# A change to a kernel

A Trainium2 kernel in raw Bass. Each change is traced through the code before it is run; then its result is given, and at the end why.

## The inputs

From the reference program:

~~~python
D_MODEL = 2048
BATCH = 1
SEQ = 256
DEPTH = 1
D_MIX = D_MODEL
HG_DK = 128
HG_DV = 128
HG_WIDTH = D_MIX // 2
HG_HEADS = HG_WIDTH // HG_DV
HG_QK = HG_HEADS * HG_DK
GDN_DK = 128
GDN_DV = 128
GDN_WIDTH = D_MIX - HG_WIDTH
GDN_HEADS = GDN_WIDTH // GDN_DV
GDN_QK = GDN_HEADS * GDN_DK
CONV_K = 4
CHUNK = 64
D_FF = 4 * D_MODEL
N_MOD = 6
EPS = 1e-6
HG_COLS = 2 * HG_QK + 2 * HG_WIDTH
GDN_CONV_CH = 2 * GDN_QK + GDN_WIDTH
GDN_COLS = GDN_CONV_CH + GDN_WIDTH + 2 * GDN_HEADS
IN_COLS = HG_COLS + GDN_COLS
MEM_LEN = 256
HEAD_DIM = 64
A_WIDTH = 3 * D_MODEL // 8
A_HEADS = A_WIDTH // HEAD_DIM
A_PATTERNS = ((128, 1), (512, 4), (2048, 16))
B_WIDTH = D_MODEL // 4
B_HEADS = B_WIDTH // HEAD_DIM
BLOCK_Q = 128
C_HEADS = 4
C_VW = 3 * D_MODEL // 8
C_DV = C_VW // C_HEADS
C_DK = C_DV // 2
C_KW = C_HEADS * C_DK
C_GATE_RANK = 16
C_GATE_TAU = 16.0
C_CHUNK = 64
MIX_WIDTH = A_WIDTH + B_WIDTH + C_VW
PROJ_WIDTH = sum(PROJ_SPLITS)
CROSS_HEADS = 4
CROSS_DH = 128
CONV_W = 3
def setup_inputs(seed=0):
    out = dict(first_inputs(seed))
    for name, value in second_inputs(seed + 1).items():
        if name != "x":
            out[name + "_2"] = value
    return out
def setup_inputs(seed=0):
    import zlib
    import numpy as np
    out = dict(_drawn_inputs(seed))
    spreads = {}
    factors = {'post_mix_norm': 2.737,
     'pre_ffn_norm': 2.821,
     'post_ffn_norm': 2.968,
     'hg_norm': 3.543,
     'gdn_norm': 4.416,
     'mem_norm_2': 7.797,
     'f_bias_2': 64.0,
     'c_gate_b_2': 4.271,
     'c_norm_2': 3.324,
     'norm_cross_2': 8.0,
     'conv_b_2': 36.177,
     'norm_ffn_2': 8.0}
    for name, (base, spread) in spreads.items():
        noise = np.random.default_rng([zlib.crc32(name.encode()), seed]).standard_normal(out[name].shape)
        drawn = base * np.exp(spread * noise) if base else spread * noise
        out[name] = __import__('jax').numpy.asarray(drawn.astype(out[name].dtype))
    for name, factor in factors.items():
        out[name] = (out[name] * factor).astype(out[name].dtype)
    return out
~~~

## The kernel

This version passes the check below. Parts that the changes do not touch are left out, as marked.

~~~python
import numpy as np
import concourse.bass as bass
from concourse import mybir
from contextlib import ExitStack
F32 = mybir.dt.float32
F32R = mybir.dt.float32r
U8 = mybir.dt.uint8
ALU = mybir.AluOpType
ACT = mybir.ActivationFunctionType
AX = mybir.AxisListType.X
ds = bass.ds
D, T = 2048, 256
KT = D // 128
TT = T // 128
CH = 128
H1, DH = 8, 128
GRP = H1 * DH
INC = 8 * GRP + 2 * H1
DFF = 4 * D
EPS = 1e-6
# ... lines 21 to 27 left out
UW = 1024
RAWN, SPN = 4, 4
# ... lines 30 to 32 left out
def mod_loads(half_row, pair, *positions):
    return {j: (half_row, pair + n) for n, j in enumerate(positions)}
# ... lines 35 to 38 left out
        self.ada, self.phase, self.mid = ada, phase, mid
# ... lines 40 to 46 left out
    u, n, done, signals = 0, len(first_loads), [1] * 4, [1] * 4
    rel = {m: ("first", x[1] + 1) if x[0] == "w" else ("mod", mod_sums[x]) for m, x in enumerate(first_loads)}
    prev = dict(end=dict(u=None, done=list(done), banks=4, width=UW, out=first_out, col=first_out[2]))
    ada = 0
# ... lines 51 to 84 left out
    tail.at = dict(u=u, n=n, ada=ada, done=list(done), signals=list(signals), prev=prev["end"])
# ... lines 86 to 102 left out
    count = (d <= 128).astype(int) + (d % 4 == 0) + (d % 16 == 0)
# ... lines 104 to 111 left out
def block_pair(nc, a, out, stop=None):
    with ExitStack() as ctx:
        sems = {}
        def S(name):
            if name not in sems:
                sems[name] = ctx.enter_context(nc.semaphore(name))
            return sems[name]
        def psb(name, shape, dt=F32):
# ... lines 120 to 126 left out
        MOD = psb("modulation", [128, 4, D])
        CF = psb("tables", [128, 6, 128])
# ... lines 129 to 132 left out
        SM = psb("small", [128, 256])
# ... lines 134 to 138 left out
        IDENT, ONES, UPPER, AFTER, NEG_T, CAUSAL = (CF[:, j, :] for j in range(6))
        LT = [("lhs_high", [128, KT, T], F32R), ("lhs_low", [128, KT, T], F32R)]
        LH, LL, P = region(*LT, ("proj", [128, TT, INC], F32))
# ... lines 142 to 146 left out
        LH2, LL2, X, Y, L2H, L2L, NAT, VEC = region(
            ("lhs2_high", [128, KT, T], F32R), ("lhs2_low", [128, KT, T], F32R),
            ("x2_rows", [128, TT, D], F32), ("y_rows", [128, TT, D], F32),
            ("hid_high", [128, 8, T], F32R), ("hid_low", [128, 8, T], F32R), ("hid_rows", [128, TT, UW], F32),
            ("vec", [128, D], F32))
# ... lines 152 to 157 left out
        PS = ctx.enter_context(nc.psum_tensor("banks", [128, 8, 512], F32))
        NARROW1 = 2 * H1
        GROUPS = [(0, 6), (6, 4), (10, 4), (14, 2)]
        FIRST_LOADS = []
        for q, (k0, nk) in enumerate(GROUPS):
# ... lines 163 to 181 left out
        first = (LH, LL)
        second = (LH2, LL2)
        hid = (L2H, L2L)
        def whole(name, out_kind, tensor, cols, lhs=second, kn=KT, hooks0=None):
            chunks = []
            for c0 in range(0, cols, UW):
                w = min(UW, cols - c0)
                chunks.append(ck(name, 0, c0, kn, w, lhs, (out_kind, tensor, c0, 0), phase=hooks0 if c0 == 0 else None))
            return chunks
        def in1(j, phase=None, ada=None, col0=0):
            return ck("w_in", 0, j * UW + col0, KT, UW - col0, first, ("copy", P, j * UW + col0, 0), phase=phase, ada=ada)
        def up1(c, step=0, phase=None, ada=None):
            return ck("w_ff1", 0, c * UW, KT, UW, second, ("relu", NAT, 0, 0), col_step=step * UW, phase=phase, ada=ada)
        def down1(c, step=0, phase=None, ada=(None, None)):
            return [ck("w_ff2", c * UW, h * UW, 8, UW, hid, ("add", Y, h * UW, 0), row_step=step * UW,
                       phase=phase if h == 0 else "none", ada=ada[h]) for h in range(2)]
# ... lines 198 to 203 left out
        def down2(c, step=0, phase=None):
            kn = min(8, (DFF2 - c * UW) // 128)
            return [ck("w_down_2", c * UW, h * UW, kn, UW, hid, ("add", X, h * UW, 0), row_step=step * UW,
                       phase=phase if h == 0 else "none") for h in range(2)]
# ... lines 208 to 210 left out
        for n, j in enumerate((6, 7, 0, 1, 2, 3)):
            for x in ((1, 2, 3, 5, 7), (1, 2, 3, 5, 6, 7))[n >= 4]:
                in_ada.setdefault(j, {})[x] = divmod(sum(len(y) for y in in_ada.values()), 8)
        segs = [(1, [in1(5, "conv0", None, 512), in1(6, "conv1", in_ada[6]), in1(7, "conv2", in_ada[7])] +
# ... lines 215 to 225 stand in the diff
            "kv": [(1, whole("w_ckv_2", "copy", KV, 2 * XH * XD, lhs=(LL2, MEML), hooks0="norm_mem"))],
            "cq": [(1, whole("w_cq_2", "copy", QX, XH * XD, hooks0="norm_cross"))],
            "co": [(1, whole("w_co_2", "add", X, D, kn=4, hooks0="cross"))],
            "ffn2": [(1, up2(0, phases=("norm_ffn2", None))), (1, up2(1, phases=("hid2", None))),
                     (4, down2(0, 1, "hid_wait") + up2(2, 1, ("hid2", None))),
                     ],
        }
# ... lines 233 to 238 stand in the diff
            SLOT_OF[id(c)] = slot_no
            slot_no += c.kn
        for n, c in enumerate(stages["mix2"][0][1]):
            c.tiles = OUT_TILES[n // 2]
        for name, part in stages.items():
# ... lines 244 to 251 left out
        RELEASE, TAIL = number(segs, FIRST_LOADS, DVE_SUMS, ("copy", P, 4 * UW, 0))
        round_of, r = {}, 0
# ... lines 254 to 258 left out
        def sp_chunk(sp, c, i):
            n = c.at["n"]
            def load(dst, src):
                nonlocal n
                if n >= RAWN:
                    kind, value = RELEASE[n - RAWN]
# ... lines 265 to 345 left out
        def out_banks(c, i, kinds):
            p = c.at["prev"]
            if p is None or p["out"][0] not in kinds:
                return
            q = c.step["prev"] if i is not None else p
            for b in range(p["banks"]):
                h, t = divmod(b, 2)
                count = val(p["done"][b], c.ddone[b], i)
                last = b == p["banks"] - 1 and p["u"] is not None
                unit = val(p["u"], c.du, i) if last else None
                yield (b, t, h, min(512, p["width"] - 512 * h), count, (S("unit_used"), unit) if last else
                       (S(f"bank_done{b}"), DONE_BUT_LAST(c, b, i)), val(p["col"], q["col"] - p["col"], i))
# ... lines 358 to 360 left out
        def act_evac(act, c, i):
            for b, t, h, w, count, (sem, value), col in out_banks(c, i, ("copy", "relu")):
                kind, dst = c.at["prev"]["out"][0:2]
                act.wait_ge(sem, value)
                lo = col + 512 * h
# ... lines 366 to 372 stand in the diff
                dve.tensor_tensor(o, o, PS[:, b, 0:w], ALU.add).then_inc(S(f"bank_free{b}"), 1)
            for b, t, h, w, count, _, _ in out_banks(c, i, ("relu",)):
                dve.wait_ge(S(f"bank_free{b}"), count)
                o = NAT[:, t, 512 * h:512 * h + w]
                dve.tensor_tensor(o, o, o, ALU.mult).then_inc(S("hid_squared"), 1)
        def pe_round(pe, r, rows, kt0, nk, i=None, step=0, f0=0):
            if r >= 4:
                pe.wait_ge(S("round_free"), val(r - 3, step, i))
            bank = PS[:, 4 + r % 4, :].rearrange("p (k t) -> p k t", k=2)
            for k in range(nk):
                for t in range(TT):
                    c0 = f0 + (kt0 + k) * 128
                    tr = nc.tensor.transpose(bank[:, k, 128 * t:128 * t + 128], rows[:, t, c0:c0 + 128], IDENT)
            tr.then_inc(S("round_ready"), 1)
        def act_round(act, r, lh, kt0, nk, i=None, step=0):
            act.wait_ge(S("round_ready"), val(r + 1, step, i))
            act.activation(lh[:, kt0:kt0 + nk, :].rearrange("p k t -> p (k t)"), PS[:, 4 + r % 4, 0:nk * T],
                           ACT.Copy).then_inc(S("round_high"), 1)
        HIGHS = {}
        def dve_round(dve, r, lh, ll, kt0, nk, nhigh, i=None, step=0, hstep=0):
            dve.wait_ge(S("round_high"), val(nhigh, hstep, i))
            dve.tensor_tensor(ll[:, kt0:kt0 + nk, :].rearrange("p k t -> p (k t)"), PS[:, 4 + r % 4, 0:nk * T],
# ... lines 395 to 416 stand in the diff
                self.eng = eng
            def __call__(self, ins):
                Chain.n += 1
                ins.then_inc(S("vector_step"), 1)
# ... lines 421 to 447 stand in the diff
        def row_vector(name, cols=D):
            return a[name].rearrange("(o n) -> o n", o=1).to_broadcast([128, cols])
        COND = COLS[:, 112:128]
# ... lines 451 to 664 left out
            def run(self, unit):
                while self.at is not None and self.at <= unit:
                    step = next(self.program, "end")
                    assert step is None or step == "end" or step > self.at
                    self.at = None if step == "end" else self.at + 1 if step is None else step
# ... lines 670 to 680 left out
            def wait(self, eng, name, count):
                eng.wait_ge(S(f"decay_{name}"), count + (0 if self.first else self.TOTAL[name]))
# ... lines 683 to 809 left out
        def cols(x, c0, n=GRP):
# ... lines 811 to 820 left out
        def bank_cols(b0, nb):
            return PS[:, b0:b0 + nb, :].rearrange("p b n -> p (b n)")
# ... lines 823 to 860 left out
        def pe_mix1(pe):
# ... lines 862 to 943 left out
            def heads(o, a_, b_, start=True, stop=True):
# ... lines 945 to 949 left out
            heads(0, XT[:, 0, :], RHS[:, 0, :]).then_inc(S("z_ready"), 1)
            pe.wait_ge(S("z_copied"), 1)
            heads(1, K21, Z[:, 0, :]).then_inc(S("c21_ready"), 1)
            pe.wait_ge(S("rhs_made"), 3)
            heads(0, XT[:, 1, :], RHS[:, 1, :]).then_inc(S("z_ready"), 1)
            heads(1, QKG[:, 0, :], Z[:, 0, :]).then_inc(S("gdn_out"), 1)
            pe.wait_ge(S("z_copied"), 2)
            for h in range(H1):
                hs = slice(128 * h, 128 * h + 128)
# ... lines 959 to 965 stand in the diff
                act.activation(MOD[:, comp, :], bank_cols(4 * comp, 4), ACT.Copy).then_inc(S("mod_copied"), 1)
            act.wait_ge(S("hg_turned"), 1)
            act.activation(LB[:, 2, :], bank_cols(4, 4), ACT.Sigmoid).then_inc(S("hg_gated"), 1)
# ... lines 969 to 1033 left out
        ADA_IN = 4 * KT
# ... lines 1035 to 1181 left out
        def with_narrow1(n, fns):
# ... lines 1183 to 1197 left out
            else:
                pe[0] = lambda pe: pe_narrow_turn(pe, 0, NARROW1)
                pe[3] = lambda pe: pe.wait_ge(S("narrow_taken"), 1)
                dve[0] = lambda dve: dve_narrow_take(dve, 0, P[:, :, 8 * GRP:8 * GRP + NARROW1], NARROW1, 0)
            return dict(pe=pe, act=act, dve=dve)
# ... lines 1203 to 1214 stand in the diff
        def dve_norm_rows(dve, link, name, dst, src, w, shift=None):
            for t in range(TT):
                dve_rstd(dve, name, t)
                for c0, c1 in ((0, D),) if t < TT - 1 else ((0, D // 2), (D // 2, D)):
                    last = dve.scalar_tensor_tensor(out=dst[:, t, c0:c1], in0=src[:, t, c0:c1], scalar=rstd(name, t),
                                                    in1=w[:, c0:c1], op0=ALU.mult, op1=ALU.mult)
                    if shift is not None:
                        link(last)
                        last = dve.tensor_tensor(dst[:, t, c0:c1], dst[:, t, c0:c1], shift[:, c0:c1], ALU.add)
                    if t == TT - 1:
                        last.then_inc(S("h_ready"), 1)
        def pool_norm_ffn1(pool):
# ... lines 1227 to 1229 left out
            pool.wait_ge(S("round_ready"), round_of["mix1"] + 8)
            pool.dma_start(X[:, :, :], a["x"].rearrange("(t p) d -> p t d", p=128)).then_inc(S("x2_in"), 16)
            pool.dma_start(VEC[:, :], row_vector("post_mix_norm")).then_inc(S("vecs_in"), 16)
# ... lines 1233 to 1267 stand in the diff
                    base, step = HID[id(c)], 4 if i is not None else 0
                    if j == 0:
                        pe.wait_ge(S("hid_squared"), val(4 * base + 4, 4 if i is not None else 0, i))
                    pe_round(pe, round_of["hid1"] + 4 * base + j, NAT, 2 * j, 2, i, step)
                return f
            def act_j(j):
                def f(act, c, i):
                    act_round(act, round_of["hid1"] + 4 * HID[id(c)] + j, L2H, 2 * j, 2, i, 4 if i is not None else 0)
                return f
            def dve_j(j):
                def f(dve, c, i):
                    r = 4 * HID[id(c)] + j
                    st = 4 if i is not None else 0
                    dve_round(dve, round_of["hid1"] + r, L2H, L2L, 2 * j, 2, nhigh_of["hid1"] + r + 1, i, st, st)
                return f
            return dict(pe=[pe_j(j) for j in range(4)], act=[act_j(j) for j in range(4)], dve=[dve_j(j) for j in range(4)])
        HID, AT = {}, {}
# ... lines 1285 to 1311 left out
        def dve_y_whole(dve, name):
            for b in range(4):
                dve.wait_ge(S(f"bank_free{b}"), AT[name]["done"][b])
        def pool_norm_in2(pool):
            pool.wait_ge(S("h_ready"), 2)
            pool.dma_start(VEC[:, :], row_vector("post_ffn_norm")).then_inc(S("vecs_in"), 16)
            pool.wait_ge(S("round_ready"), round_of["hid1_last"] + 4)
            pool.dma_start(VEC2, row_vector("norm_mix_2")).then_inc(S("vecs_in"), 16)
            pool_rstd(pool, "post_ffn")
            pool_rstd(pool, "mix_in")
            pool.wait_ge(S("rstd_ready"), MEANS_BEFORE["mix_in"] + TT)
# ... lines 1323 to 1345 stand in the diff
        FL = 3 * NA + 3 * BH * HD
# ... lines 1347 to 1350 left out
        LBF = LB[:, :, :].rearrange("p j n -> p (j n)")
# ... lines 1352 to 1358 left out
        MAXES, SUMS = SM[:, 32:48], SM[:, 48:64]
        BPS = (4, 6, 7, 5)
        MEMR = LBF[:, 0:4096].rearrange("p (t d) -> p t d", t=TT)
# ... lines 1362 to 1401 left out
        def pe_mix2(pe):
# ... lines 1403 to 1431 left out
            def value(h):
# ... lines 1433 to 1442 left out
            def attention(first_head, heads):
                for n in range(heads + 4):
                    if n < heads:
                        score(first_head + n)
                    if 2 <= n < heads + 2:
                        turn(first_head + n - 2)
# ... lines 1449 to 1463 stand in the diff
                                 start=True, stop=True).then_inc(S("distances_ready"), 1)
# ... lines 1465 to 1555 left out
        def act_mix2(act):
# ... lines 1557 to 1565 left out
            def expo(h):
                act.wait_ge(S("maxed"), h + 1)
                for t, (c0, c1) in enumerate(((0, 128), (128, 384))):
                    m = 2 * (h % 8) + t
                    last = act.activation(ER[:, h % 3, c0:c1], ER[:, h % 3, c0:c1], ACT.Exp, bias=MAXES[:, m:m + 1],
                                          accum_out=SUMS[:, m:m + 1])
# ... lines 1572 to 1577 left out
            def attention(first_head, heads):
                for n in range(heads + 2):
                    if n >= 2:
                        ptcopy(first_head + n - 2)
                    if n < heads:
# ... lines 1583 to 1593 stand in the diff
            qk_copy(0)
            yield 20
# ... lines 1596 to 1644 left out
            for b in range(4):
                act.wait_ge(S(f"bank_free{b}"), AT["w_out_ab"]["done"][b])
            for t in range(TT):
                act.activation(P2[:, t, RC:RC + 768], P2[:, t, RC:RC + 768], ACT.Silu).then_inc(S("gla_gate"), 1)
# ... lines 1649 to 1658 stand in the diff
        def log_sigmoid_args(dve, link, x, neg, ab):
            link(dve.tensor_scalar(neg, x, -1.0, None, ALU.mult))
            link(dve.tensor_tensor(ab, x, neg, ALU.max))
        def dve_mix2(dve):
# ... lines 1663 to 1694 left out
            def attention(first_head, heads):
                for n in range(heads + 4):
                    if n >= 4:
                        output(first_head + n - 4)
                    if n < heads:
# ... lines 1700 to 1706 stand in the diff
            yield from attention(0, AH)
# ... lines 1708 to 1798 left out
        def pool_norm_mem(pool):
            pool_rstd(pool, "mem")
            pool.wait_ge(S("unit_used"), AT["norm_mem"]["u"])
            pool.dma_start(VEC2, row_vector("norm_cross_2")).then_inc(S("vecs_in"), 16)
            pool_rstd(pool, "cross_in")
        def act_norm_mem(act):
            act_split(act, "norm_mem", LL2)
# ... lines 1806 to 1812 stand in the diff
            dve_y_whole(dve, "norm_mem")
            dve_rows_ready(dve)
            dve.wait_ge(S("vecs_in"), 80)
            dve_norm_rows(dve, link, "cross_in", Y, X, VEC2)
# ... lines 1817 to 1823 stand in the diff
        XQT = YF[:, 0:1024].rearrange("p (h t) -> p h t", h=XH)
# ... lines 1825 to 1919 left out
        def pool_norm_ffn2(pool):
            pool.wait_ge(S("h_ready"), 6)
            pool.dma_start(VEC[:, :], row_vector("norm_ffn_2")).then_inc(S("vecs_in"), 16)
# ... lines 1923 to 1940 stand in the diff
            HID[id(c)] = n
        waits2 = [c for _, cs in segs for c in cs if c.phase == "hid_wait" and c.w is a["w_down_2"]]
# ... lines 1943 to 1945 left out
        def hid2_step(j, nk, last_j=7):
# ... lines 1947 to 1952 left out
            def act_f(act, c=None, i=None):
# ... lines 1954 to 1956 left out
                dst, func, done = ((GT, ACT.Silu, "gate_silu"), (L2H, ACT.Copy, "hid_high2"))[j % 2]
# ... lines 1958 to 1992 left out
                    dve.tensor_tensor(g, g, bank[:, 0:nk, :], ALU.mult).then_inc(S("round_free"), 1)
# ... lines 1994 to 2001 left out
        steps = [hid2_step(j, 2) for j in range(8)]
# ... lines 2003 to 2005 left out
        hid2 = dict(pe=spread(0), act=spread(1), dve=spread(2))
        last_steps = [hid2_step(j, 2 if j < 2 else 1, 3) for j in range(4)]
        def all_of(n):
            def f(eng):
                for s in last_steps:
                    s[n](eng)
# ... lines 2012 to 2016 left out
        def wait_hidden(pe, c, i):
            if c.w is a["w_ff2"]:
                wait_hid(pe, c, i)
# ... lines 2020 to 2053 stand in the diff
            lane = Lane(MIX2[which](eng))
            def run(c, j, i):
                fns = PHASES.get(c.phase, {}).get(which, [])
                if 0 <= j < len(fns) and fns[j]:
                    fns[j](eng, *(() if c.phase not in TURNED and c.phase != "hid_wait" else (c, i)))
                if id(c) in SLOT_OF and SLOT_OF[id(c)] + j >= 0:
                    lane.run(SLOT_OF[id(c)] + j)
                elif c.phase == "norm_mem":
                    assert lane.at is None
            return run
        def stream(chunk_fn, eng, *more):
            for iters, chunks in segs:
# ... lines 2066 to 2068 left out
                else:
                    with eng.Fori(0, iters) as i:
                        for c in chunks:
                            chunk_fn(eng, c, i, *more)
        block = ctx.enter_context(nc.Block())
        @block.sync
# ... lines 2075 to 2080 stand in the diff
            stream(act_chunk, act, hooks_for("act", act), act_evac)
            act_end(act)
# ... lines 2083 to 2116 left out
        add(name, array if name in _WHOLE else array[0])
# ... lines 2118 to 2127 left out
~~~

## The check

Each version is built for the chip and then run in the instruction-level simulator with its race detector on. The run must end, and the outputs must be finite and agree with the reference within bounds. A version can fail by a data race, a semaphore race, a deadlock, NaN or inf, wrong values, a read of memory that it has not written, or a refusal by the build. The simulator fills memory that was never written with NaN and refuses most reads of bytes that still belong to an earlier tile. The race detector takes semaphore waits and drains, with what follows from them, as order. Queue order serves between TensorE's matmuls and transposes, except in the row-tile case below; on another engine it does not order a compute instruction's write after an earlier compute instruction's read, whatever the distance. It also counts as data races, when nothing orders them, two engines on one PSUM bank and 32-partition quadrant, reads included; two matmuls from different row tiles of one tiling mode into one bank and quadrant; and two Pool instructions in which different Q7 cores both read or both write the same 16 partitions, the cores being counted from each operand's start partition. A wait on an engine's compute instruction covers its earlier compute instructions. Most reads of SBUF or PSUM bytes last written under another tensor's name are refused, padding included.

## Change 1, to the kernel above

~~~diff
--- before.py
+++ after.py
@@ -215,11 +215,11 @@
                  [in1(j, None, in_ada[j]) for j in range(4)])]
         in_segs = len(segs)
         stages = {
-            "mix1": [(1, whole("w_out", "copy", Y, D, hooks0="mix1"))],
-            "ffn1": [(1, [up1(0, phase="norm_ffn1", ada=mod_loads(6, 4, 1, 3, 5, 7))]), (1, [up1(1, phase="hid1")]),
+            "mix1": [(1, whole("w_out", "post", Y, D, hooks0="mix1"))],
+            "ffn1": [(1, [up1(0, phase="norm_ffn1", ada=mod_loads(6, 4, 1, 3, 5, 7))]), (1, [up1(1, phase="hid1", ada=mod_loads(7, 0, 0, 1, 2, 3))]),
                      (6, down1(0, 1, "hid_wait") + [up1(2, 1, "hid1")]),
-                     (1, down1(6, phase="hid_wait", ada=(mod_loads(7, 0, 1, 3), mod_loads(7, 2, 1, 3)))),
-                     (1, down1(7, phase="hid1_last", ada=(mod_loads(7, 4, 1, 3), mod_loads(7, 6, 1, 3))))],
+                     (1, down1(6, phase="hid_wait", ada=(mod_loads(7, 4, 1, 3), mod_loads(7, 6, 1, 3)))),
+                     (1, down1(7, phase="hid1_last"))],
             "in2": [(1, whole("w_in_2", "copy", P2, INC2 - 8, hooks0="norm_in2"))],
             "mix2": [(1, [ck("w_out_2", r0, h * UW, kn, UW, (P2R, P2R), ("add", X, h * UW, 0), phase=ph if h == 0 else None)
                           for r0, kn, ph in ((0, 10, "w_out_ab"), (1280, 6, "w_out_c")) for h in range(2)])],
@@ -233,6 +233,9 @@
         stages["ffn2"][2] = (3, down2(0, 1, "hid_wait") + up2(2, 1, ("hid2", None)))
         stages["ffn2"] += [(1, down2(3, phase="hid_wait") + up2(5, 0, ("hid2", None))),
                            (1, down2(4, phase="hid_wait")), (1, down2(5, phase="hid2_last"))]
+        stages["ffn1"][-1][1][1].phase = "ffn1_tail"
+        stages["co"][0][1][1].phase = "co_tail"
+        stages["ffn2"][-1][1][1].phase = "ffn2_tail"
         OUT_TILES = [256 * k for k in range(6)] + [2304 + 256 * k for k in range(4)], [1536, 1792, 3328, 3584, 3848, 4104]
         SLOT_OF, slot_no = {}, 0
         for c in stages["in2"][0][1] + stages["mix2"][0][1]:
@@ -366,7 +369,15 @@
                 o = dst[:, t, lo:lo + w] if isinstance(lo, int) else dst[:, t, ds(lo, w)]
                 act.activation(o, PS[:, b, 0:w], ACT.Relu if kind == "relu" else ACT.Copy).then_inc(
                     S(f"bank_free{b}"), 1)
+            for b, t, h, w, count, (sem, value), col in out_banks(c, i, ("post",)):
+                act.wait_ge(sem, value)
+                act_square(act, "post_mix", b + 4 * (col // UW), PS[:, b, 0:w], PARTS["post_mix"][:, t, col // 512 + h:col // 512 + h + 1])
         def dve_evac(dve, c, i):
+            for b, t, h, w, count, (sem, value), col in out_banks(c, i, ("post",)):
+                dve.wait_ge(sem, value)
+                dve.wait_ge(S("squares_summed"), SQUARES_BEFORE["post_mix"] + b + 4 * (col // UW) + 1)
+                dve.tensor_tensor(Y[:, t, col + 512 * h:col + 512 * h + w], PS[:, b, 0:w],
+                                  MOD[:, 0, col + 512 * h:col + 512 * h + w], ALU.mult).then_inc(S(f"bank_free{b}"), 1)
             for b, t, h, w, count, (sem, value), col in out_banks(c, i, ("add",)):
                 dve.wait_ge(sem, value)
                 o = c.at["prev"]["out"][1][:, t, col + 512 * h:col + 512 * h + w]
@@ -395,22 +406,34 @@
                               lh[:, kt0:kt0 + nk, :].rearrange("p k t -> p (k t)").bitcast(F32),
                               ALU.subtract).then_inc(S("round_free"), 1)
         nhigh_of = {nm: r - 20 for nm, r in round_of.items()}
-        def pe_split(pe, name, rows, nk=KT, ready=None):
-            halves = ready and ready[0] is S("h_ready") and ready[1] > 1
+        def pe_split(pe, name, rows, nk=KT, ready=None, first=0, wait=True):
             if ready:
-                pe.wait_ge(ready[0], ready[1] - 1 if halves else ready[1])
+                pe.wait_ge(*ready)
             r0 = round_of[name]
-            for j in range(0, nk, 2):
-                if halves and j == nk // 2:
-                    pe.wait_ge(*ready)
-                pe_round(pe, r0 + j // 2, rows, j, min(2, nk - j))
-            pe.wait_ge(S("round_free"), r0 + (nk + 1) // 2)
-        def act_split(act, name, lh, nk=KT):
-            for j in range(0, nk, 2):
-                act_round(act, round_of[name] + j // 2, lh, j, min(2, nk - j))
-        def dve_split(dve, name, lh, ll, nk=KT):
-            for j in range(0, nk, 2):
-                dve_round(dve, round_of[name] + j // 2, lh, ll, j, min(2, nk - j), nhigh_of[name] + j // 2 + 1)
+            for j in range(first, first + nk, 2):
+                pe_round(pe, r0 + j // 2, rows, j, 2)
+            if wait:
+                pe.wait_ge(S("round_free"), r0 + (first + nk) // 2)
+        def tile_waits(name, *steps):
+            def wait(k):
+                def f(pe):
+                    pe.wait_ge(S("round_free"), round_of[name] + k // 2 + 1)
+                return f
+            def both(f, g):
+                def run(pe):
+                    f(pe)
+                    g(pe)
+                return run
+            fns = [wait(k) if k % 2 == 0 else None for k in range(KT)]
+            for k, f in steps:
+                fns[k] = both(f, fns[k]) if fns[k] else f
+            return fns
+        def act_split(act, name, lh, nk=KT, first=0):
+            for j in range(first, first + nk, 2):
+                act_round(act, round_of[name] + j // 2, lh, j, 2)
+        def dve_split(dve, name, lh, ll, nk=KT, first=0):
+            for j in range(first, first + nk, 2):
+                dve_round(dve, round_of[name] + j // 2, lh, ll, j, 2, nhigh_of[name] + j // 2 + 1)
         class Chain:
             n = 0
             def __init__(self, eng):
@@ -421,27 +444,65 @@
                 self.eng.wait_ge(S("vector_step"), Chain.n)
         NORMS = ["norm_in", "hg_heads", "gdn_heads", "post_mix", "pre_ffn", "post_ffn", "mix_in", "gla_heads", "mem",
                  "cross_in", "ffn2_in", "final"]
-        def act_squares(act, name, rows, n=D):
-            m, q = NORMS.index(name), NSQ.index(name)
-            for t in range(TT):
-                act.wait_ge(S("rows_ready"), 2 * q - 1 + t)
-                sq = act.activation(PS[:, 4:8, :].rearrange("p b n -> p (b n)"), rows[:, t, :], ACT.Square,
-                                    accum_out=SM[:, 2 * m + t:2 * m + t + 1])
-                sq.then_inc(S("squares_summed"), 1)
-                act.wait_ge(S("squares_summed"), 2 * q + t + 1)
         NSQ = [n for n in NORMS if not n.endswith("heads")]
+        JOINT = ("post_mix", "post_ffn", "ffn2_in", "final")
+        SQUARES = dict(post_mix=8, pre_ffn=4, post_ffn=6, mix_in=4, ffn2_in=6, final=6)
+        PARTS = {n: SM[:, c0:c0 + TT * m].rearrange("p (t j) -> p t j", t=TT) for n, c0, m in (
+            ("post_mix", 64, 4), ("pre_ffn", 72, 2), ("post_ffn", 76, 3), ("mix_in", 82, 2), ("ffn2_in", 64, 3), ("final", 70, 3))}
+        def before(counts):
+            return {n: sum(counts(x) for x in NORMS[:m]) for m, n in enumerate(NORMS)}
+        SQUARES_BEFORE = before(lambda n: SQUARES.get(n, TT) if n in NSQ else 0)
+        ROWS_BEFORE = before(lambda n: dict(pre_ffn=4, mix_in=4, mem=TT, cross_in=TT).get(n, 0))
+        MEANS_BEFORE = before(lambda n: 1 if n.endswith("heads") or n in JOINT else TT)
+        JUNK = PS[:, 4:8, :].rearrange("p b n -> p (b n)")
         def rstd(name, t):
             m = NORMS.index(name)
             return SM[:, 2 * m + t:2 * m + t + 1]
-        MEANS_BEFORE = {n: sum(1 if x.endswith("heads") else TT for x in NORMS[:m]) for m, n in enumerate(NORMS)}
+        def act_square(act, name, n, src, total):
+            act.activation(JUNK[:, 0:src.shape[1]], src, ACT.Square, accum_out=total).then_inc(S("squares_summed"), 1)
+            act.wait_ge(S("squares_summed"), SQUARES_BEFORE[name] + n + 1)
+        def act_squares(act, name, rows):
+            for t in range(TT):
+                act.wait_ge(S("rows_ready"), ROWS_BEFORE[name] + t + 1)
+                act_square(act, name, t, rows[:, t, :], rstd(name, t))
+        def act_squares_first_half(act, name, rows, c):
+            for t in range(TT):
+                for b in (t, 2 + t):
+                    act.wait_ge(S(f"bank_free{b}"), c.at["done"][b])
+                act_square(act, name, t, rows[:, t, 0:UW], PARTS[name][:, t, 0:1])
+        def act_squares_last_half(act, name, rows, done):
+            for b in range(4):
+                h, t = divmod(b, 2)
+                act.wait_ge(S(f"bank_free{b}"), done[b])
+                act_square(act, name, TT + b, rows[:, t, UW + 512 * h:UW + 512 * h + 512], PARTS[name][:, t, 1 + h:2 + h])
+        def act_squares_pieces(act, name, rows):
+            for n in range(4):
+                t, h = divmod(n, 2)
+                act.wait_ge(S("rows_ready"), ROWS_BEFORE[name] + n + 1)
+                act_square(act, name, n, rows[:, t, UW * h:UW * h + UW], PARTS[name][:, t, h:h + 1])
         def dve_rstd(dve, name, t=None, stat=None, n=D):
             if stat is None:
-                dve.wait_ge(S("squares_summed"), 2 * NSQ.index(name) + t + 1)
+                dve.wait_ge(S("squares_summed"), SQUARES_BEFORE[name] + t + 1)
                 stat = rstd(name, t)
             dve.tensor_scalar(stat, stat, 1.0 / n, EPS, ALU.mult, ALU.add).then_inc(S("mean_ready"), 1)
             dve.wait_ge(S("rstd_ready"), MEANS_BEFORE[name] + (t or 0) + 1)
+        def dve_rstd_joint(dve, link, name):
+            m = NORMS.index(name)
+            stat = SM[:, 2 * m:2 * m + TT]
+            dve.wait_ge(S("squares_summed"), SQUARES_BEFORE[name] + SQUARES[name])
+            link(dve.tensor_reduce(stat, PARTS[name], AX, ALU.add))
+            dve.tensor_scalar(stat, stat, 1.0 / D, EPS, ALU.mult, ALU.add).then_inc(S("mean_ready"), 1)
+            dve.wait_ge(S("rstd_ready"), MEANS_BEFORE[name] + 1)
+        def dve_rstd_pieces(dve, link, name, t):
+            part, stat = PARTS[name], rstd(name, t)
+            dve.wait_ge(S("squares_summed"), SQUARES_BEFORE[name] + 2 * t + 2)
+            link(dve.tensor_tensor(stat, part[:, t, 0:1], part[:, t, 1:2], ALU.add))
+            dve.tensor_scalar(stat, stat, 1.0 / D, EPS, ALU.mult, ALU.add).then_inc(S("mean_ready"), 1)
+            dve.wait_ge(S("rstd_ready"), MEANS_BEFORE[name] + t + 1)
         def pool_rstd(pool, name, stat=None):
-            for t, x in enumerate([rstd(name, t) for t in range(TT)] if stat is None else [stat]):
+            m = NORMS.index(name)
+            stats = [SM[:, 2 * m:2 * m + TT]] if name in JOINT else [rstd(name, t) for t in range(TT)]
+            for t, x in enumerate(stats if stat is None else [stat]):
                 pool.wait_ge(S("mean_ready"), MEANS_BEFORE[name] + t + 1)
                 nc.gpsimd.tensor_tensor(x, x, MINUS_HALF[:, 0:x.shape[1]], ALU.pow).then_inc(S("rstd_ready"), 1)
         MINUS_HALF = SM[:, 240:256]
@@ -959,7 +1020,7 @@
                 nc.tensor.matmul(slot(0, h), QKG[:, 1, hs], Z[:, 1, hs], start=True, stop=False)
                 mm = nc.tensor.matmul(slot(0, h), QK21[:, hs], Z[:, 0, hs], start=False, stop=True)
             mm.then_inc(S("gdn_out"), 1)
-            pe_split(pe, "mix1", P, ready=(S("mix1_ready"), 1))
+            pe_split(pe, "mix1", P, ready=(S("mix1_ready"), 1), wait=False)
         def act_mix1(act):
             for comp in range(2):
                 act.wait_ge(S("mod_summed"), comp + 1)
@@ -1203,12 +1264,24 @@
         REL = MODF[0:33, 7680:7680 + AH + 384]
         VEC2 = NAT[:, :, :].rearrange("p t n -> p (t n)")
         TURNED = ("hid1", "hid2")
-        def dve_residual(dve, link, name, coef):
-            for t in range(TT):
-                dve_rstd(dve, name, t)
-                link(dve.scalar_tensor_tensor(out=Y[:, t, :], in0=Y[:, t, :], scalar=rstd(name, t), in1=coef,
-                                              op0=ALU.mult, op1=ALU.mult))
-                dve.tensor_tensor(X[:, t, :], X[:, t, :], Y[:, t, :], ALU.add).then_inc(S("rows_ready"), 1)
+        def dve_residual(dve, link, name, rows):
+            dve_rstd_joint(dve, link, name)
+            for t in range(TT):
+                for h in range(2):
+                    cs = slice(UW * h, UW * h + UW)
+                    dve.scalar_tensor_tensor(out=X[:, t, cs], in0=rows[:, t, cs], scalar=rstd(name, t), in1=X[:, t, cs],
+                                             op0=ALU.mult, op1=ALU.add).then_inc(S("rows_ready"), 1)
+        def dve_norm_half(dve, link, name, h, w, shift=None):
+            cs = slice(UW * h, UW * h + UW)
+            for t in range(TT):
+                if h == 0 and name not in JOINT:
+                    dve_rstd_pieces(dve, link, name, t)
+                last = dve.scalar_tensor_tensor(out=Y[:, t, cs], in0=X[:, t, cs], scalar=rstd(name, t), in1=w[:, cs],
+                                                op0=ALU.mult, op1=ALU.mult)
+                if shift is not None:
+                    link(last)
+                    last = dve.tensor_tensor(Y[:, t, cs], Y[:, t, cs], shift[:, cs], ALU.add)
+            last.then_inc(S("h_ready"), 1)
         def dve_rows_ready(dve):
             for t in range(TT):
                 dve.memset(SM[:, 232 + t:233 + t], 0.0).then_inc(S("rows_ready"), 1)
@@ -1233,35 +1306,54 @@
             pool.dma_start(VEC2, row_vector("pre_ffn_norm")).then_inc(S("vecs_in"), 16)
             pool_rstd(pool, "post_mix")
             pool_rstd(pool, "pre_ffn")
-        def act_norm_ffn1(act):
-            act_squares(act, "post_mix", Y)
-            act_squares(act, "pre_ffn", X)
-            act_split(act, "norm_ffn1", LH2)
-        def pe_mod_sum(pe, name, row, steps):
+        def pe_mod_sum(pe, row, steps):
             pe.wait_ge(S("ada_used"), steps)
             for b in range(4):
-                pe.wait_ge(S(f"bank_free{b}"), AT[name]["done"][b])
-                mm = nc.tensor.matmul(PS[:, b, :], ONES, MOD[:, row, 512 * b:512 * b + 512], start=True, stop=True)
+                mm = nc.tensor.matmul(PS[:, 4 + b, :], ONES, MOD[:, row, 512 * b:512 * b + 512], start=True, stop=True)
             mm.then_inc(S("mod_summed"), 1)
-        def pe_norm_ffn1(pe):
-            pe_mod_sum(pe, "norm_ffn1", 2, ADA_IN + KT)
-            pe_split(pe, "norm_ffn1", Y, ready=(S("h_ready"), 2))
-        def dve_norm_ffn1(dve):
-            link = Chain(dve)
-            for b in range(4):
-                dve.wait_ge(S(f"bank_free{b}"), AT["norm_ffn1"]["done"][b])
-            dve_rows_ready(dve)
+        def norm_steps(name, squares, residual, w, shift=None, more=()):
+            h0 = H_BEFORE[name]
+            def pe_first(pe):
+                pe_split(pe, name, Y, 8, ready=(S("h_ready"), h0 + 1), wait=False)
+            def pe_second(pe):
+                pe_split(pe, name, Y, 8, ready=(S("h_ready"), h0 + 2), first=8, wait=False)
+            def act_first(act):
+                squares(act)
+                act_split(act, name, LH2, 8)
+            def act_second(act):
+                act_split(act, name, LH2, 8, first=8)
+            def dve_first(dve):
+                link = Chain(dve)
+                residual(dve, link)
+                dve_norm_half(dve, link, NORM_OF[name], 0, w, shift)
+                dve_split(dve, name, LH2, LL2, 8)
+            def dve_half(dve):
+                dve_norm_half(dve, Chain(dve), NORM_OF[name], 1, w, shift)
+            def dve_second(dve):
+                dve_split(dve, name, LH2, LL2, 8, first=8)
+                for f in more:
+                    f(dve)
+            return dict(pe=tile_waits(name, (0, pe_first), (4, pe_second)), act=[act_first, None, None, None, act_second],
+                        dve=[dve_first, dve_half, None, None, dve_second])
+        H_BEFORE = dict(norm_ffn1=0, norm_in2=2, norm_ffn2=8)
+        NORM_OF = dict(norm_ffn1="pre_ffn", norm_in2="mix_in", norm_ffn2="ffn2_in")
+        def pe_mod2(pe):
+            pe_mod_sum(pe, 2, ADA_IN + KT)
+        def dve_mod2(dve):
             dve.wait_ge(S("vecs_in"), 32)
-            dve.wait_ge(S("x2_in"), 16)
             dve.tensor_tensor(MOD[:, 0, :], MOD[:, 0, :], VEC[:, :], ALU.mult)
             dve.wait_ge(S("mod_summed"), 3)
-            link(dve.scalar_tensor_tensor(out=MOD[:, 2, :], in0=bank_cols(0, 4), scalar=1.0, in1=VEC2, op0=ALU.add,
-                                          op1=ALU.mult))
-            dve_residual(dve, link, "post_mix", MOD[:, 0, :])
-            dve_norm_rows(dve, link, "pre_ffn", Y, X, MOD[:, 2, :], MOD[:, 1, :])
-            dve_split(dve, "norm_ffn1", LH2, LL2)
+            dve.scalar_tensor_tensor(out=MOD[:, 2, :], in0=bank_cols(4, 4), scalar=1.0, in1=VEC2, op0=ALU.add,
+                                     op1=ALU.mult)
+        def residual_ffn1(dve, link):
+            dve.wait_ge(S("x2_in"), 16)
+            dve_residual(dve, link, "post_mix", Y)
+        def clear_y(dve):
+            dve.wait_ge(S("round_free"), round_of["norm_ffn1"] + 8)
             dve.memset(Y[:, :, :], 0.0).then_inc(S("y_cleared"), 1)
             dve.wait_ge(S("y_cleared"), 1)
+        norm_ffn1 = norm_steps("norm_ffn1", lambda act: act_squares_pieces(act, "pre_ffn", X), residual_ffn1, MOD[:, 2, :],
+                               MOD[:, 1, :], more=[clear_y])
         def hid1_fns(nk):
             def pe_j(j):
                 def f(pe, c, i):
@@ -1323,23 +1415,33 @@
             pool.memset(REL[32:33, 0:AH], 1.0).then_inc(S("cleared"), 1)
             pool.dma_start(REL[0:32, 0:AH], a["rel_table_2"]).then_inc(S("rel_in"), 16)
             pool.dma_start(REL[0:33, AH:AH + 384], a["distances"]).then_inc(S("rel_in"), 16)
-        def act_norm_in2(act):
-            act_squares(act, "post_ffn", Y)
-            act_squares(act, "mix_in", X)
-            act_split(act, "norm_in2", LH2)
-        def pe_norm_in2(pe):
-            pe_mod_sum(pe, "norm_in2", 3, ADA_IN + 3 * KT)
-            pe_split(pe, "norm_in2", Y, ready=(S("h_ready"), 4))
-        def dve_norm_in2(dve):
-            link = Chain(dve)
-            dve_y_whole(dve, "norm_in2")
-            dve_rows_ready(dve)
+        FFN1_TAIL = stages["ffn1"][-1][1][1]
+        ZROWS = MOD[:, 0:TT, :]
+        def pe_ffn1_tail(pe):
+            pe_mod_sum(pe, 3, ADA_IN + 3 * KT)
+        def act_ffn1_tail(act):
+            act.wait_ge(S("mod_copied"), 3)
+            act_squares_first_half(act, "post_ffn", Y, FFN1_TAIL)
+        def dve_ffn1_gate(dve):
             dve.wait_ge(S("vecs_in"), 64)
             dve.wait_ge(S("mod_summed"), 4)
-            link(dve.tensor_tensor(MOD[:, 3, :], bank_cols(0, 4), VEC[:, :], ALU.mult))
-            dve_residual(dve, link, "post_ffn", MOD[:, 3, :])
-            dve_norm_rows(dve, link, "mix_in", Y, X, VEC2)
-            dve_split(dve, "norm_in2", LH2, LL2)
+            dve.tensor_tensor(MOD[:, 3, :], bank_cols(4, 4), VEC[:, :], ALU.mult).then_inc(S("mod_copied"), 1)
+        def dve_ffn1_rows(dve):
+            dve.wait_ge(S("mod_copied"), 3)
+            for t in range(TT):
+                dve.tensor_tensor(ZROWS[:, t, 0:UW], Y[:, t, 0:UW], MOD[:, 3, 0:UW], ALU.mult)
+        def residual_in2(dve, link):
+            dve_y_whole(dve, "norm_in2")
+            for b in range(4):
+                h, t = divmod(b, 2)
+                cs = slice(UW + 512 * h, UW + 512 * h + 512)
+                last = dve.tensor_tensor(ZROWS[:, t, cs], Y[:, t, cs], MOD[:, 3, cs], ALU.mult)
+            link(last)
+            dve_residual(dve, link, "post_ffn", ZROWS)
+        def squares_in2(act):
+            act_squares_last_half(act, "post_ffn", Y, AT["norm_in2"]["done"])
+            act_squares_pieces(act, "mix_in", X)
+        norm_in2 = norm_steps("norm_in2", squares_in2, residual_in2, VEC2)
         SH = AH + BH
         NA = AH * HD
         QA, KA, VA, QB, KB, VB = 0, NA, 2 * NA, 3 * NA, 3 * NA + BH * HD, 3 * NA + 2 * BH * HD
@@ -1449,15 +1551,15 @@
                     if n >= 4:
                         value(first_head + n - 4)
                     yield
-            yield 4
+            yield 10
             pe_narrow(pe, 1, second, NARROW, round_of["norm_in2"] + 8)
-            yield 8
+            yield 12
             pe_narrow_turn(pe, 1, NARROW)
             pe.wait_ge(S("cleared"), 2)
             pe.wait_ge(S("rel_in"), 32)
             for h in range(AH):
-                if h % 2 == 0:
-                    yield 9 + h // 2
+                if h % 3 == 0:
+                    yield 13 + h // 3
                 if h >= 2:
                     pe.wait_ge(S("distance_row"), h - 1)
                 nc.tensor.matmul(PS[:, 6 + h % 2, 0:384], REL[:, h:h + 1].to_broadcast([33, 128]), REL[:, AH:AH + 384],
@@ -1583,11 +1685,11 @@
                         expo(first_head + n)
                     yield
             act_narrow_high(act, 1, 3, NARROW)
-            yield 4
+            yield 10
             act_narrow_copy(act, 1, NARROW)
             for h in range(AH):
-                if h % 2 == 0:
-                    yield 9 + h // 2
+                if h % 3 == 0:
+                    yield 13 + h // 3
                 act.wait_ge(S("distances_ready"), h + 1)
                 act.activation(TOE[:, h, :], PS[:, 6 + h % 2, 0:384], ACT.Copy).then_inc(S("distance_row"), 1)
             yield 18
@@ -1649,10 +1751,10 @@
             for t in range(TT):
                 yield
                 act.wait_ge(S("mem_in"), 32)
-                act.wait_ge(S("rows_ready"), 2 * NSQ.index("mem") - 1 + t)
+                act.wait_ge(S("rows_ready"), ROWS_BEFORE["mem"] + t + 1)
                 act.activation(MEM_SQUARE, MEMR[:, t, :], ACT.Square, accum_out=rstd("mem", t)).then_inc(
                     S("squares_summed"), 1)
-                act.wait_ge(S("squares_summed"), 2 * NSQ.index("mem") + t + 1)
+                act.wait_ge(S("squares_summed"), SQUARES_BEFORE["mem"] + t + 1)
             yield 116
             for r in range(5, 8):
                 out_high(r)
@@ -1700,7 +1802,7 @@
                         logits(first_head + n)
                     yield
             dve_narrow_low(dve, 1, NARROW)
-            yield 8
+            yield 12
             dve_narrow_take(dve, 1, P2[:, :, TAIL2:TAIL2 + 8], NARROW, 16)
             yield 37
             dve.wait_ge(S("bias_a_in"), 16 * AH)
@@ -1806,7 +1908,7 @@
             act.wait_ge(S("round_free"), round_of["norm_mem"] + 8)
             act_squares(act, "cross_in", X)
         def pe_norm_mem(pe):
-            pe_split(pe, "norm_mem", MEMR, ready=(S("h_ready"), 6))
+            pe_split(pe, "norm_mem", MEMR, ready=(S("h_ready"), 6), wait=False)
         def dve_norm_mem(dve):
             link = Chain(dve)
             dve_split(dve, "norm_mem", LL2, MEML)
@@ -1817,7 +1919,7 @@
         def act_norm_cross(act):
             act_split(act, "norm_cross", LH2)
         def pe_norm_cross(pe):
-            pe_split(pe, "norm_cross", Y, ready=(S("h_ready"), 8))
+            pe_split(pe, "norm_cross", Y, ready=(S("h_ready"), 8), wait=False)
         def dve_norm_cross(dve):
             dve_split(dve, "norm_cross", LH2, LL2)
         YF = Y[:, :, :].rearrange("p t d -> p (t d)")
@@ -1923,18 +2025,18 @@
             pool_rstd(pool, "ffn2_in")
             pool.wait_ge(S("h_ready"), 10)
             pool.dma_start(VEC[:, :], row_vector("norm_final_2")).then_inc(S("vecs_in"), 16)
-        def act_norm_ffn2(act):
-            act_squares(act, "ffn2_in", X)
-            act_split(act, "norm_ffn2", LH2)
-        def pe_norm_ffn2(pe):
-            pe_split(pe, "norm_ffn2", Y, ready=(S("h_ready"), 10))
-        def dve_norm_ffn2(dve):
-            link = Chain(dve)
-            dve_y_whole(dve, "norm_ffn2")
-            dve_rows_ready(dve)
+        CO_TAIL, FFN2_TAIL = stages["co"][0][1][1], stages["ffn2"][-1][1][1]
+        def act_co_tail(act):
+            act.wait_ge(S("round_free"), round_of["cross"] + 2)
+            act_squares_first_half(act, "ffn2_in", X, CO_TAIL)
+        def residual_ffn2(dve, link):
             dve.wait_ge(S("vecs_in"), 96)
-            dve_norm_rows(dve, link, "ffn2_in", Y, X, VEC[:, :])
-            dve_split(dve, "norm_ffn2", LH2, LL2)
+            dve_rstd_joint(dve, link, "ffn2_in")
+        norm_ffn2 = norm_steps("norm_ffn2", lambda act: act_squares_last_half(act, "ffn2_in", X, AT["norm_ffn2"]["done"]),
+                               residual_ffn2, VEC)
+        def act_ffn2_tail(act):
+            act.wait_ge(S("round_free"), round_of["hid2"] + 44)
+            act_squares_first_half(act, "final", X, FFN2_TAIL)
         GT = MOD[:, 2, :].rearrange("p (k t) -> p k t", k=8)
         turns2 = [c for _, cs in segs for c in cs if c.phase == "hid2"]
         for c, n in zip(turns2, (0, 1, 4)):
@@ -2020,34 +2122,41 @@
             else:
                 pe.wait_ge(S("hid_low2"), val(LOWS_BEFORE[id(c)], 4 if i is not None else 0, i))
         phases = [*[(f"conv{n}", with_narrow1(n, conv_fns(n))) for n in range(3)],
-                  ("mix1", dict(pe=[pe_mix1], act=[None, act_mix1], dve=[None, dve_mix1])),
-                  ("norm_ffn1", dict(pe=[pe_norm_ffn1], act=[act_norm_ffn1], dve=[dve_norm_ffn1])),
+                  ("mix1", dict(pe=tile_waits("mix1", (0, pe_mix1), (11, pe_mod2)), act=[None, act_mix1],
+                                dve=[None, dve_mix1] + [None] * 8 + [dve_mod2])),
+                  ("norm_ffn1", norm_ffn1),
                   ("hid1", hid1_fns(4)), ("hid_wait", dict(pe=[wait_hidden])), ("hid1_last", last_hid1()),
-                  ("norm_in2", dict(pe=[pe_norm_in2], act=[act_norm_in2], dve=[dve_norm_in2])),
-                  ("norm_mem", dict(pe=[pe_norm_mem], act=[act_norm_mem], dve=[dve_norm_mem])),
-                  ("norm_cross", dict(pe=[pe_norm_cross], act=[act_norm_cross], dve=[dve_norm_cross])),
+                  ("ffn1_tail", dict(pe=[None, pe_ffn1_tail], act=[None, None, act_ffn1_tail],
+                                     dve=[None, dve_ffn1_gate, None, dve_ffn1_rows])),
+                  ("norm_in2", norm_in2),
+                  ("norm_mem", dict(pe=tile_waits("norm_mem", (0, pe_norm_mem)), act=[act_norm_mem], dve=[dve_norm_mem])),
+                  ("norm_cross", dict(pe=tile_waits("norm_cross", (0, pe_norm_cross)), act=[act_norm_cross], dve=[dve_norm_cross])),
                   ("cross", dict(pe=[pe_cross], act=[act_cross], dve=[dve_cross])),
-                  ("norm_ffn2", dict(pe=[pe_norm_ffn2], act=[act_norm_ffn2], dve=[dve_norm_ffn2])),
+                  ("norm_ffn2", norm_ffn2), ("co_tail", dict(act=[act_co_tail])), ("ffn2_tail", dict(act=[act_ffn2_tail])),
                   ("hid2", hid2), ("hid2_last", hid2_last)]
         POOL = {"mix1": pool_mix1, "norm_ffn1": pool_norm_ffn1, "norm_in2": pool_norm_in2, "mix2": pool_mix2,
                 "norm_mem": pool_norm_mem, "norm_ffn2": pool_norm_ffn2}
         pool_order = list(POOL)
         def act_end(act):
-            act_squares(act, "final", X)
+            act_squares_last_half(act, "final", X, TAIL.at["done"])
         def dve_end(dve):
             link = Chain(dve)
             dve_evac(dve, TAIL, None)
-            for b in range(4):
-                dve.wait_ge(S(f"bank_free{b}"), TAIL.at["done"][b])
-            dve_rows_ready(dve)
+            dve_rstd_joint(dve, link, "final")
             dve.wait_ge(S("vecs_in"), 112)
-            dve_norm_rows(dve, link, "final", Y, X, VEC[:, :])
+            for t in range(TT):
+                for cs in (slice(0, UW), slice(UW, D)):
+                    dve.scalar_tensor_tensor(out=Y[:, t, cs], in0=X[:, t, cs], scalar=rstd("final", t), in1=VEC[:, cs],
+                                             op0=ALU.mult, op1=ALU.mult).then_inc(S("h_ready"), 1)
         def pool_end(pool):
             pool_rstd(pool, "final")
-            for t in range(TT):
-                pool.wait_ge(S("h_ready"), 11 + t)
-                pool.dma_start(out[128 * t:128 * t + 128, :], Y[:, t, :]).then_inc(S("out_written"), 16)
-            pool.wait_ge(S("out_written"), 32)
+        def sp_end(sp):
+            for n in range(4):
+                t, h = divmod(n, 2)
+                sp.wait_ge(S("h_ready"), 11 + n)
+                sp.dma_start(out[128 * t:128 * t + 128, UW * h:UW * h + UW], Y[:, t, UW * h:UW * h + UW]).then_inc(
+                    S("out_written"), 16)
+            sp.wait_ge(S("out_written"), 64)
         PHASES = dict(phases)
         MIX2 = dict(pe=pe_mix2, act=act_mix2, dve=dve_mix2)
         def hooks_for(which, eng):
@@ -2075,6 +2184,7 @@
         def _(sp):
             sp_first(sp)
             stream(sp_chunk, sp)
+            sp_end(sp)
         @block.scalar
         def _(act):
             act_first(act)
~~~

### Trace

1. Hunk list.
- Stages: `w_out` output kind becomes "post"; ada loads (half row 7) move to `up1(1)` and `down1(6)`. Three tail phases are named.
- Evacuation: ACT squares banks 0-3 into `JUNK` (banks 4-7); DVE multiplies by `MOD[:, 0]` into Y and increments `bank_free`.
- Split helpers: half splits, `tile_waits`.
- Statistics: `PARTS` in SM columns 64-85; new count tables for `squares_summed`, `rows_ready`, `mean_ready`.
- `mix1`: no final wait; `pe_mod2` at 11 and `dve_mod2` at 10 move the row 2 sum to banks 4-7.
- Norms ffn1, in2 and ffn2 become half steps; `ZROWS` lies in MOD rows 0-1.
- mix2: narrow and distance yields move later. The end: joint statistic, four output DMAs on SP.

2. "post" evacuation. Chunk 0 of `w_out` gives col 0, chunk 1 col 1024. For b=0..3, h,t = divmod(b,2). Squares index `b + 4 * (col // UW)` is 0..3, then 4..7. `PARTS["post_mix"][:, t, col // 512 + h]` is j=0,1, then 2,3. Eight squares match `post_mix=8`. ACT waits on PE's bank semaphore, reads bank b, writes bank 4, increments `squares_summed`. DVE waits for `SQUARES_BEFORE + b + 4*(col // UW) + 1` before it reads bank b, so the two readers of one bank are ordered. The ACT square is in each case followed by its own wait, so the next JUNK write is ordered too.

3. Does `pe_mod2` write banks 4-7 while the last mix1 rounds are still read? `tile_waits` at k=10 gives only `round_of + 6`; rounds 6 and 7 have no direct wait there. PE at position 11 has, however, issued tile 10, which needs DVE's low half of that weight. `dve_mix1` sits at DVE position 1, and DVE's stream runs it, split included, long before tile 10. A wait on a DVE instruction covers its earlier ones, and each DVE round waited on ACT's high. The handshake lines of the weight split are left out; on that reading the bank writes are ordered.

4. Can `dve_mod2` at 10 deadlock against `pe_mod2` at 11? DVE waits `mod_summed` 3, incremented by PE after tile 10. If DVE's position 10 ran before it made low(10), both would stop. The chunk loops are left out. The printed hook guards `0 <= j` and `SLOT_OF[id(c)] + j >= 0`, so negative j occurs: some producer hooks run behind their tile. With such a lag of one on DVE, low(10) exists before the hook. This stays an open risk, not a finding.

5. Does `ada_used` reach 80 that early? `ADA_IN + KT` = 64 + 16. The in1 chunks carry 32 pairs, 64 k-steps. The printed later pairs are (6,4..7), (7,0..7): 12 pairs, 24 steps. The final count 112 minus 24 is 88, which is at least 80 before `up1(0)`, provided each pair counts two. Row 3 needs 112: the moved loads finish in `down1(6)`, h=1, pairs 6 and 7, before the tail of `down1(7)`. For row 3 that closes on these counts; for row 2 they show 80 only before `up1(0)`, not yet at position 11 of `mix1`.

6. `dve_mod2` drops its link. MOD rows 0 and 2 are next read by DVE in the evacuation and in `dve_norm_half`. Those reads come after waits on PE's bank completion, and PE's later tiles waited on DVE lows issued after `dve_mod2`. The same chain orders ACT's first JUNK write in bank 4 after DVE's read of `bank_cols(4, 4)`. VEC and VEC2 arrive from DMAs gated by `round_ready` mix1+8, with `vecs_in` 32 waited.

7. norm_ffn1. `dve_rstd_joint` links `tensor_reduce`, covering the earlier Y writes of the evacuation, then waits on Pool's `rstd_ready`. The residual increments `rows_ready` four times; ACT pieces wait for 1..4 and increment squares 4 times; `dve_rstd_pieces` waits for 2t+2. The write of Y in `dve_norm_half` follows its read in the residual through that chain. Banks 4,5 written by ACT are reused by PE only after `h_ready`, downstream of it.

8. Halves. `pe_first` waits h0+1, rounds 0-3; `pe_second` at 4 waits h0+2, rounds 4-7, each with `round_free` r-3. `dve_half` at 1 needs nothing from PE. `act_second` and `dve_second` at 4 meet PE at 4, after tiles 0-3. Tile 8 waits for round 4. LH2 columns 8-15 are not read before then. `clear_y` waits for all eight rounds, hence PE's last read of Y.

9. ffn1 tail and norm_in2. PE sums row 3 into banks 4-7; DVE's gate waits `mod_summed` 4 and makes `mod_copied` 3 (ACT gave 2); ACT waits for 3 before JUNK, so bank order holds. `dve_ffn1_rows` waits for the same increment, covering the gate and the evacuation, which must precede hook 0 because the old `dve_y_whole` hook waited on it. ZROWS rows 0,1 had their last readers in norm_ffn1. Squares: 2 + 4 = 6. REL, inside MOD row 3, is loaded only after the mix_in `rstd_ready`, past the last MOD row 3 read.

10. Counts. `rows_ready`: 4 + 4 = 8 before mem, as the old 2*5-1 gave 9 for its first wait. `h_ready`: 2, 4, 6, 8, 10, then 11..14, matching `sp_end`. `vecs_in` 64, 80, 96, 112 unchanged. `out_written` 4*16 = 64.

11. mix2. `pe_narrow` at 10 reads all LH2 tiles; PE has passed tile 9, whose low follows `dve_second` at 4 on DVE. ACT's copy at 10 and DVE's take at 12 meet PE at equal positions. Distances run 13..16 for 12 heads, before 18.

12. co and ffn2 tails. ACT writes banks 4,5 after `round_free` cross+2 and hid2+44; 5*8+4 = 44 rounds. The hook is at position 0, so the short chunks (4 and about 3 tiles) reach it. The last half reads X after `bank_free`. DVE's joint reduce is linked, covering its X adds. The final VEC load waits h_ready 10, after its last read.

13. SM columns 64-85: printed users are 0-63 and 232 up; other users stand in left-out lines. ffn2_in and final reuse 64-75 after the post_mix and pre_ffn reads, many waits later.

14. Weighing. No printed line leads to a fault. The riskiest new access is `pe_mod2` writing banks 4-7 at tile 11, closed by the low-half chain after `dve_mix1`; the 10 against 11 pairing is the main remaining danger, a deadlock if DVE's hooks do not lag. The forecast is a pass.

Verdict before the run: it passes the check (chance of passing: 68 in 100).

### Result

The version passed the check. It also gave the right result on a Trainium2 chip.

## Why change 1 passed

A near version failed with a semaphore race:

~~~text
SemaphoreRace: DVE (I-6027) waits for semaphore $229 vecs_in >= 48, which can be met by Pool (I-18158) (incremented it to 48) and also by Pool (I-18160) (incremented it to 64): on hardware the wait may pass after either.
~~~

From that version to this one:

~~~diff
--- before.py
+++ after.py
@@ -1424,5 +1424,5 @@
             act_squares_first_half(act, "post_ffn", Y, FFN1_TAIL)
         def dve_ffn1_gate(dve):
-            dve.wait_ge(S("vecs_in"), 48)
+            dve.wait_ge(S("vecs_in"), 64)
             dve.wait_ge(S("mod_summed"), 4)
             dve.tensor_tensor(MOD[:, 3, :], bank_cols(4, 4), VEC[:, :], ALU.mult).then_inc(S("mod_copied"), 1)
@@ -1438,5 +1438,4 @@
                 last = dve.tensor_tensor(ZROWS[:, t, cs], Y[:, t, cs], MOD[:, 3, cs], ALU.mult)
             link(last)
-            dve.wait_ge(S("vecs_in"), 64)
             dve_residual(dve, link, "post_ffn", ZROWS)
         def squares_in2(act):
@@ -2037,5 +2036,5 @@
                                residual_ffn2, VEC)
         def act_ffn2_tail(act):
-            act.wait_ge(S("round_free"), r)
+            act.wait_ge(S("round_free"), round_of["hid2"] + 44)
             act_squares_first_half(act, "final", X, FFN2_TAIL)
         GT = MOD[:, 2, :].rearrange("p (k t) -> p k t", k=8)
~~~

The near version broke at `dve_ffn1_gate`, which moves the read of VEC from the old `norm_in2` hook up into the tail of `down1(7)`. In `pool_norm_in2`, Pool starts the `post_ffn_norm` load into VEC (`vecs_in` to 48). After `pool.wait_ge(S("round_ready"), round_of["hid1_last"] + 4)` it starts the `norm_mix_2` load into VEC2 (to 64). Nothing between them waits for the first load's increment, for the gate's wait or for its read of VEC.

The gate needs only the first load, so the near version waited there for 48. Its message states the rule: that wait "can be met by" the increment to 48 and "also by" the one to 64. The DMA page likewise warns that two DMAs in flight on one semaphore can fill each other's count.

The present gate waits for 64, the sum of every `vecs_in` increment started by then, and the later wait in `residual_in2` is gone. The next load, in `pool_norm_mem`, comes much later, behind `unit_used` and earlier Pool work that needs DVE's results.

The stronger wait makes no cycle: its last condition is the `hid1_last` rounds, whose phase stands on the first `down1(7)` chunk, ahead of `ffn1_tail` on the second.

The near version also had `r` in `act_ffn2_tail`; the message does not speak of it, and no run of that edit alone is shown.

The trace in hindsight. The outcome was right, but the deciding risk was hardly examined. Step 10 only lists "`vecs_in` 64, 80, 96, 112 unchanged"; it does not ask which increments can meet the moved wait of 64. Step 9 follows `mod_summed` and `mod_copied` through the gate and leaves `vecs_in` out.

Recounted: 112 minus 24 is 88; squares 2 + 4 = 6; rows 4 + 4 = 8; outputs 4 × 16 = 64.

Steps 3, 4 and 6 rested on left-out chunk loops, step 4 on a guessed lag of DVE's hooks; step 13 rested on left-out users of SM. The pass settles step 4's doubt (no deadlock) and finds no race in steps 3 and 6 in the simulator; the chip run separately gave right results.

To carry over. When a wait on a semaphore shared by several DMAs moves earlier, list the increments already startable there: an intermediate count is ambiguous if a later increment is ordered neither after the wait nor after the increments it counts. In that case wait for their full sum and check that the last of them does not depend on the waiter.
